# A change to a kernel

A Trainium2 kernel in raw Bass. Each change is traced through the code before it is run; then its result is given, and at the end why.

## The inputs

From the reference program:

~~~python
D_MODEL = 1024
BATCH = 1
SEQ = 512
DEPTH = 1
GRID_W = 64
CTX_LEN = 256
N_MOD = 6
DIFF_HEADS = 4
DIFF_DH = 64
DIFF_VD = 2 * DIFF_DH
ATTN_WIDTH = DIFF_HEADS * DIFF_VD
HY_WIDTH = D_MODEL - ATTN_WIDTH
HY_ORDER = 2
HY_DIRS = 2
HY_EMB_DIM = 33
HY_BANDS = (HY_EMB_DIM - 1) // 2
HY_FILTER_ORDER = 64
HY_DECAY_TARGET = 1e-2
HY_FAST_DECAY_PCT = 0.3
HY_SLOW_DECAY_PCT = 1.5
Q_COLS = DIFF_HEADS * 2 * DIFF_DH
K_COLS = Q_COLS
V_COLS = ATTN_WIDTH
HY_COLS = (HY_ORDER + 1) * HY_WIDTH
IN_COLS = Q_COLS + K_COLS + V_COLS + HY_COLS
MIX_WIDTH = ATTN_WIDTH + HY_WIDTH
D_FF = 2816
SHORT_CONV = 3
ROPE_BASE = 10000.0
QBLOCK = 128
EPS = 1e-6
F32 = jnp.float32
MEM_LEN = 256
MIX_WIDTH_2 = D_MODEL
HGRN_WIDTH = MIX_WIDTH_2 // 2
MLSTM_WIDTH = MIX_WIDTH_2 - HGRN_WIDTH
HGRN_HEADS = 4
HGRN_HEAD_DIM = HGRN_WIDTH // HGRN_HEADS
MLSTM_HEADS = 4
MLSTM_HEAD_DIM = MLSTM_WIDTH // MLSTM_HEADS
CONV_WIDTH = 5
XATTN_HEADS = 4
XATTN_HEAD_DIM = D_MODEL // XATTN_HEADS
CHUNK = 64
def setup_inputs(seed=0):
    out = dict(first_inputs(seed))
    for name, value in second_inputs(seed + 1).items():
        if name != "x":
            out[name + "_2"] = value
    return out
def setup_inputs(seed=0):
    import zlib
    import numpy as np
    out = dict(_drawn_inputs(seed))
    spreads = {}
    factors = {'norm_mix': 8.0,
     'norm_ffn': 8.0,
     'lam_q1': 8.0,
     'lam_k1': 8.0,
     'lam_q2': 3.715,
     'lam_k2': 24.747,
     'subln': 8.0,
     'hy_conv_b': 8.0,
     'hy_freq': 8.0,
     'hy_norm': 8.0,
     'ffn_conv_b': 8.0,
     'norm_xattn_2': 8.0,
     'norm_mem_2': 7.825,
     'hgrn_norm_2': 2.779,
     'mlstm_conv_b_2': 8.0,
     'mlstm_norm_2': 3.15,
     'norm_mlp_2': 6.518}
    for name, (base, spread) in spreads.items():
        noise = np.random.default_rng([zlib.crc32(name.encode()), seed]).standard_normal(out[name].shape)
        drawn = base * np.exp(spread * noise) if base else spread * noise
        out[name] = __import__('jax').numpy.asarray(drawn.astype(out[name].dtype))
    for name, factor in factors.items():
        out[name] = (out[name] * factor).astype(out[name].dtype)
    return out
~~~

## The kernel

This version passes the check below. Parts that the changes do not touch are left out, as marked.

~~~python
import math
from contextlib import ExitStack
import concourse.bass as bass
from concourse import mybir
import numpy as np
F32 = mybir.dt.float32
I32 = mybir.dt.int32
ALU = mybir.AluOpType
ACT = mybir.ActivationFunctionType
AX = mybir.AxisListType.X
P = 128
D = 1024
# ... lines 13 to 15 left out
KD = D // P
# ... lines 17 to 34 left out
LEVELS = [2, 4, 8, 16, 32, 64, 128]
# ... lines 36 to 39 left out
          ("b_in_2", 36), ("gate_b", 1), ("hgrn_norm_2", 4), ("mlstm_conv_w_2", 40), ("mlstm_conv_b_2", 8),
          ("mlstm_norm_2", 4)]
PCOL = {}
NPAR = 0
for _n, _w in PARAMS:
    PCOL[_n] = (NPAR, NPAR + _w)
    NPAR += _w
CONSTS = [("ident", 128), ("swap", 128), ("neg_t", 4)]
CCOL = {}
NCON = 0
for _n, _w in CONSTS:
    CCOL[_n] = (NCON, NCON + _w)
    NCON += _w
V_ORDER = list(range(FFT))
HY_STEPS = {0: 2, 1: 3, 2: 4, 3: 5, 4: 6, 5: 7, 7: 8, 8: 9, 9: 10, 11: 11}
HY_SPLITS = {0: [(1, 0), (1, 1)], 1: [(1, 2)], 2: [(1, 3)], 4: [(2, 0)], 5: [(2, 1)], 6: [(2, 2)], 8: [(2, 3)]}
COLUMN_SLABS = [("hy", 2), ("mod", 8), ("in2", 7), ("in2", 8)]
STEP_MOD = {13: 8, 15: 9, 16: 10, 17: 11}
O_STEPS = {6: 0, 10: 1, 14: 2, 17: 3}
NORM_O_STEPS = {7: 0, 11: 1, 15: 2, 18: 3}
SUMMED_MODS = (4, 5, 6, 7)
XQ_STEPS = [3, 5, 8, 10]
XO_SPLIT_0, XO_SPLIT_1 = 6, 15
SPECTRA = [(o, c, m) for o in range(2) for c in ("re", "im") for m in range(2)]
PROJECTIONS = ["hi", "mv", "mq", "hg", "mk", "mo"]
# ... lines 65 to 70 stand in the diff
            (2, 1): [(6, 0)], (2, 2): [(6, 1)], (2, 3): [(6, 2)], (3, 0): [(6, 3)],
            (3, 2): [(7, 0)], (3, 3): [(7, 1)], (4, 0): [(7, 2)], (4, 1): [(7, 3)],
            (4, 2): [(8, 0)], (4, 3): [(8, 1)], (5, 0): [(8, 2)], (5, 1): [(8, 3)]}
def job_plan():
    j = []
    j += ["h1", "h2", "mod_0", "h3", "mod_1"]
    j += [f"h4_0_{t}_{d}" for t in range(NT) for d in range(2)] + ["modc_0", "mod_2"]
    j += [f"h4_1_{t}_{d}" for t in range(NT) for d in range(2)] + ["modc_1", "mod_3", "modc_2"]
    for n, (o, c, m) in enumerate(SPECTRA):
        j += [f"KE{c}_{o}_{m}", f"KO{c}_{o}_{m}"]
        if n == 1:
            j += ["modc_3", "norm_x"]
    j += ["norm_ctx"]
    j += [f"k_{m}" for m in range(HEADS)] + [f"kct_{t}" for t in range(2)]
    j += ["q_0"] + [f"kc_{n}" for n in range(2)] + [f"krot_{m}" for m in range(HEADS)] + ["q_1", "modc_4", "q_2", "q_3", "modc_5"]
    j += [f"v_{t}" for t in V_ORDER[:2]] + [f"qrot_{m}" for m in range(HEADS)] + [f"v_{t}" for t in V_ORDER[2:]]
    j += ["modc_6", "hy_0", "hy_1", "modc_7"]
    for n in range(HEADS * NT + 3):
        if n < HEADS * NT:
            j += [f"s_{n // NT}_{n % NT}_{m}_{e}" for m in (1, 0) for e in range(2)]
        if n in O_STEPS and n < HEADS * NT:
            j += [f"o_{O_STEPS[n]}"]
        if 2 <= n < HEADS * NT + 2:
            j += [f"wt_{(n - 2) // NT}_{(n - 2) % NT}_{e}" for e in range(2)]
        if n in HY_STEPS:
# ... lines 96 to 168 left out
def hgrn_groups():
    out = []
    for hp in range(2):
        hs = (2 * hp, 2 * hp + 1)
        out.append([f"lv_{h}_0" for h in hs])
        for bs in LEVELS:
# ... lines 175 to 237 left out
def two_blocks(nc, io, out_dram):
# ... lines 239 to 242 left out
    split_no = split_plan(slab_list)
# ... lines 244 to 247 left out
    with ExitStack() as ctx:
# ... lines 249 to 251 left out
        def sem(name):
            if name not in sems:
                sems[name] = ctx.enter_context(nc.semaphore(name))
            return sems[name]
# ... lines 256 to 259 left out
        arena = sb("arena", [P, TILES, 512])
# ... lines 261 to 264 left out
        masks = sb("level_masks", [P, len(LEVELS), P], mybir.dt.uint8)
# ... lines 266 to 285 left out
        def tile(a):
            return arena[:, a, :]
# ... lines 288 to 344 left out
        mix_lo, mix_hi = parts("mix_lo", 62, 8), parts("mix_hi", 46, 8)
        xn, xn_lo, xn_hi = tiles(48, 8), parts("xn_lo", 48, 8), parts("xn_hi", 58, 8)
        xq_in, xq_lo, xq_hi = tiles(70, 8), parts("xq_lo", 70, 8), parts("xq_hi", 48, 8)
        mlp_hi = parts("mlp_hi", 70, 8)
        ff_lo, ff_hi = parts("ff_lo", 16, FFH[0]), parts("ff_hi", 32, FFH[0])
        ffa = [tile(28 + n) for n in range(4)]
        hx = tiles(0, 8)
        hx_hi, hx_lo = parts("hx_hi", 62, 8), parts("hx2_lo", 0, 8)
        W_hi_in2 = [parts(f"weights_hi_in2_{a}", a, 8).rearrange("p a c -> p (a c)") for a in (46, 54)]
        q2, kf, kb, Fc, Gc = (words(a, 2048) for a in (8, 12, 16, 20, 24))
        lff, lfb = words(28, 2048), words(32, 2048)
        AB = [(words(28 + 4 * i, 1024), words(30 + 4 * i, 1024)) for i in range(2)]
        S = [words(36 + 5 * i, 2560) for i in range(2)]
        masks_f = words(40, len(LEVELS) * P).rearrange("p (n t) -> p n t", t=P)
        zbuf, ebuf = [tile(36), tile(37)], [tile(38), tile(39)]
        Vh = tiles(46, 4)
        mix2 = tiles(50, 8)
        mq, mk, Vm = tiles(58, 4), tiles(70, 4), tiles(74, 4)
        mk_raw = tiles(54, 4)
        wgate = words(44, 1024).rearrange("p (k c) -> p k c", k=KD)
        wgate_hi, wgate_lo = (parts("wgate_" + n, a, 2).rearrange("p a c -> p (a c)").rearrange("p (k c) -> p k c", k=KD)
                              for n, a in (("hi", 82), ("lo", 44)))
        xg_hi = parts("xg_hi", 54, 8)
        xg_lo = [parts("xg_lo_26", 26, 6)[:, k, :] for k in range(6)] + [parts("xg_lo_14", 14, 2)[:, k, :] for k in range(2)]
        zg, reset = tile(80), tile(81)
# ... lines 370 to 376 stand in the diff
            return mD_b[h % 2] if c == "b" else [tile(24 + n) for n in range(NT)]
        m_t, m_h = tile(29), [tile(28), tile(30)]
        m_den = [tile(31), tile(22)]
        m_diag = [tile(18), tile(19)]
        br_rows, bg_rows = [[tile(8 + 2 * h + d) for d in range(2)] for h in range(HEADS - 1)], [tile(14), tile(15)]
        S2 = [tiles(32, 4), tiles(36, 4)]
        tri = words(40, 2 * P).rearrange("p (d t) -> p d t", d=2)
        mix2_lo, mix2_hi = parts("mix2_lo", 50, 8), parts("mix2_hi", 42, 8)
        memT, hm, kmem = (words(a, KD * MEM).rearrange("p (k t) -> p k t", k=KD) for a in (16, 20, 28))
        hm_lo, hm_hi = (parts(n, a, 4).rearrange("p a c -> p (a c)").rearrange("p (k t) -> p k t", k=KD)
                        for n, a in (("hm_lo", 20), ("hm_hi", 24)))
        vmem = words(32, 2 * D).rearrange("p (t e) -> p t e", t=2)
        qx = tiles(36, 8)
        xk_rows = words(58, 2 * D).rearrange("p (t e) -> p t e", t=2)
        pT = tiles(44, 2)
        pbuf = [tile(46), tile(47)]
        ao_lo, ao_hi = parts("ao_lo", 24, 8), parts("ao_hi", 16, 8)
        sq_lo, sq_hi = parts("sq_lo", 16, MH), parts("sq_hi", 32, MH)
        relu = [tile(a) for a in range(58, 62)]
        rsq = [tile(80), tile(81)]
        psum_full = sem("psum_full")
        psum_free = [sem(f"psum_free{b}") for b in range(8)]
        w_landed = [sem("w_landed0"), sem("w_landed1")]
        sq_ready, sq_used, sq_added = sem("sq_ready"), sem("sq_used"), sem("sq_added")
        rstd_ready, normed = sem("rstd_ready"), sem("normed")
# ... lines 402 to 404 left out
        def done(eng, name):
            eng.wait_ge(psum_full, jobs[name] + 1)
# ... lines 407 to 414 left out
        w_hi, w_lo = sem("w_hi"), sem("w_lo")
# ... lines 416 to 429 left out
            s = slabs[kind, n][0] % 2
            w, lo, hi = (v.rearrange("p (k c) -> p k c", k=KD)[:, :, P * m:P * m + P]
                         for v in (W[:, s, :], W_lo[:, s, :], W_lo[:, 1 - s, :]))
            return w, hi, lo
        low_parts = {key: parts(f"weights_lo_{key[0]}_{key[1]}", a, 8).rearrange("p a c -> p (a c)") for key, a in LOW_TILES.items()}
        def low(kind, n):
            return low_parts[kind, n] if (kind, n) in LOW_TILES else W_lo[:, slabs[kind, n][0] % 2, :]
        def high(kind, n):
            if kind in W_hi_in:
                return W_hi_in[kind]
            return W_hi_in2[n % 2] if kind == "in2" else W_hi[:, slabs[kind, n][0] % 2, :]
        norm_acc = {"norm_x": 50, "norm_ctx": 51, "norm_hy": 60, "norm_ffn": 80, "norm_mid": 80, "norm_mix2": 81, "norm_mem": 83, "norm_xa": 83, "norm_mlp": 83, "norm_fin": 83}
        norm_names = list(norms)
        sq_list = []
        for name, (first, n) in norms.items():
            if name == "norm_mid":
                sq_list += [(pair, k, n) for k in range(n) for pair in ("norm_mid", "norm_mix2")]
            elif name != "norm_mix2":
                sq_list += [(name, k, n) for k in range(n)]
        sq_at = {(name, k): i for i, (name, k, n) in enumerate(sq_list)}
        sq_count, c_ = [], {True: 0, False: 0}
        for name, k, n in sq_list:
            pooled = name in norm_acc
            if (0 if pooled else -1) < k < n - 1:
                c_[pooled] += 1
# ... lines 455 to 460 stand in the diff
            return None if lev in (0, 512) else (hp, 2 * lev)
        def step_last_job(hp, lev):
            return f"lv_{2 * hp + 1}_512_1" if lev == 512 else f"lv_{2 * hp + 1}_{lev}"
        block = ctx.enter_context(nc.Block())
        def rows(w, c0, n):
            return w[:, c0:c0 + n].rearrange("(k p) c -> p k c", p=P)
        @block.sync
        def _(sp):
            def load(dst, src, name):
                sp.dma_start(dst, src).then_inc(sem("ld_" + name), 16)
            load(par[:], io["params"], "par")
            load(tile(60)[0:33, :], io["pos"], "pos")
            load(w123[0:64, 0:192], io["hy_w123"], "w123")
            load(con[:], io["consts"], "con")
            load(neg_taps[:], tables["neg_taps"], "neg_taps")
            def slot_free(s):
                if s >= 2:
                    done(sp, slab_list[s - 2][2])
            def k8(s):
                return W[:, s % 2, :].rearrange("p (k c) -> p k c", k=KD)
            def put(s, dst, src):
                h = dst.shape[1] // 2
                for a, b in ((0, h), (h, dst.shape[1])):
                    sp.dma_start(dst[:, a:b], src[:, a:b]).then_inc(w_landed[s % 2], 16)
            def slab(kind, n, w, c0):
                s = slabs[kind, n][0]
                if slab_list[s - 2][:2] in LOW_TILES:
                    sp.wait_ge(w_lo, 2 * split_no[slab_list[s - 2][:2]] + 2)
# ... lines 489 to 507 left out
            for m in range(HC):
                done(sp, f"hy_{HC + m}")
                sp.dma_start(ring_columns("hy", 2, m)[0], rows(io["w_in"], 2560 + P * m, P)).then_inc(sem(f"ld_hy_columns{m}"), 16)
            for m in range(HC):
                done(sp, f"hy_{2 * HC + m}")
# ... lines 513 to 516 left out
            done(sp, f"wt_{HEADS - 1}_{NT - 1}_1")
# ... lines 518 to 552 left out
            for n in range(3, RING + 1):
                slab("in2", n, io["w_in_2"], 512 * COLUMNS[PROJECTIONS[n - 3]])
            for n in range(RING + 1, 9):
                c0 = 512 * COLUMNS[PROJECTIONS[n - 3]]
                for m in range(HC):
                    done(sp, f"{PROJECTIONS[n - 4]}_{m}")
                    sp.dma_start(ring_columns("in2", n, m)[0], rows(io["w_in_2"], c0 + P * m, P)).then_inc(sem(f"ld_columns{m}"), 16)
            sp.wait_ge(sem("gate_a"), 2)
            sp.dma_start(gate_rows[0], m_R[0:64, :]).then_inc(sem("gate_rows"), 16)
            sp.wait_ge(sem("gate_g"), 1)
            sp.dma_start(gate_rows[1], m_g[0:64, :]).then_inc(sem("gate_rows"), 16)
            done(sp, "ho_3")
# ... lines 565 to 573 left out
            done(sp, "mo_3")
# ... lines 575 to 607 left out
        def _(pe):
# ... lines 609 to 647 left out
            def split_slab(kind, n):
                pe.wait_ge(w_lo, 2 * split_no[kind, n] + 2)
# ... lines 650 to 777 left out
            for m in range(HEADS):
# ... lines 779 to 782 left out
                elif m % 2:
# ... lines 784 to 890 left out
            def up_jobs(half, u_, i, first=False):
                n0 = FFH[0] // 2 * half
                s, j0 = slabs["up", n0][0] + u_, jobs[f"up_{4 * n0}"]
                pe.wait_ge(w_lo, 2 * (split_no["up", n0] + u_ + 1) + 4 * i)
# ... lines 895 to 933 left out
            pe.wait_ge(w_lo, 2 * split_no["in2", 0] + 1)
# ... lines 935 to 937 left out
            for k in range(KD):
                if k == 4:
                    pe.wait_ge(w_lo, 2 * split_no["in2", 0] + 2)
# ... lines 941 to 945 left out
                mm(gates[:], wgate_lo[:, k, :], xg_hi[:, k, :], start=False, stop=False)
                for c, ps in zip(cols, banks):
                    mm(ps[:], w[0][:, k, c], xg_hi[:, k, :], start=k == 0, stop=False)
                    mm(ps[:], w[1][:, k, c], xg_hi[:, k, :], start=False, stop=False)
            for k in range(KD):
                operand("xg", k)
                ins = mm(gates[:], wgate_hi[:, k, :], xg_lo[k], start=False, stop=k == KD - 1)
            end(ins)
            for c, ps in zip(cols, banks):
                for k in range(KD):
                    ins = mm(ps[:], w[0][:, k, c], xg_lo[k], start=False, stop=k == KD - 1)
                end(ins)
            for n, kind in enumerate(["ff", "fb"]):
                if n:
                    w = [(h_, l_) for h_, l_ in zip(*[[v[:, k, :] for k in range(KD)] for v in split_slab("in2", 2)])]
                else:
                    pe.wait_ge(w_lo, 2 * split_no["in2", 1] + 2)
                    lo = low("in2", 1).rearrange("p (k c) -> p k c", k=KD)
                    w = [(high_parts[1][k // 4][:, k % 4, :], lo[:, k, :]) for k in range(KD)]
                for m, c in enumerate(cols):
                    ps = begin(f"{kind}_{m}")
                    for k in range(KD):
                        operand("hx", k)
                        ins = mm3(ps[:], w[k][0][:, c], w[k][1][:, c], hx_hi[:, k, :], hx_lo[:, k, :], k == 0, k == KD - 1)
                    end(ins)
# ... lines 971 to 982 stand in the diff
                    h = 2 * hp + e
                    if lev == 0:
                        b = q2[:, 512 * h:512 * h + 512]
                    if lev == 512:
                        for g in range(2):
                            ps = begin(f"lv_{h}_512_{g}")
                            for c in range(2):
                                j = 2 * g + c
                                ins = mm(ps[:, 256 * c:256 * c + 256], a[:, P * j:P * j + P],
                                         b[:, 256 * (1 - g):256 * (1 - g) + 256], start=True, stop=True)
                            end(ins)
                        continue
                    ps = begin(f"lv_{h}_{lev}")
                    for j in range(NT):
                        o = j ^ 1 if lev == 256 else j
                        ins = mm(ps[:, P * j:P * j + P], a[:, P * j:P * j + P], b[:, P * o:P * o + P], start=True, stop=True)
                    end(ins)
            def gate_columns():
                pe.wait_ge(sem("gate_a"), 2)
                ps = begin("acol")
                for t in range(NT):
                    ins = nc.tensor.transpose(ps[:, 64 * t:64 * t + 64], m_a[0:64, P * t:P * t + P], ident[0:64, 0:64])
                end(ins)
                for d, c in enumerate("fb"):
                    ps = begin(f"br_0_{c}")
                    end(mm(ps[:], ident[0:64, 32 * d:32 * d + 1].to_broadcast([64, P]), m_R[0:64, :], start=True, stop=True))
            groups = [[(hp, lev)] for hp in range(2) for lev in [0] + LEVELS]
# ... lines 1010 to 1016 stand in the diff
                        w = [(h_[:, P * m:P * m + P], l_[:, P * m:P * m + P]) for h_, l_ in w]
                else:
                    pe.wait_ge(sem("columns_lo"), HC * (3 + n - RING) + m + 1)
                    _, hi, lo = ring_columns("in2", 3 + n, m)
                    w = [(hi[:, k, :], lo[:, k, :]) for k in range(KD)]
# ... lines 1022 to 1027 stand in the diff
                        ins = mm3(ps[:], w[k][0], w[k][1], hx_hi[:, k, :], hx_lo[:, k, :], k == 0, k == KD - 1)
                end(ins)
            for n, kind in enumerate(PROJECTIONS):
                last = kind == "mo"
                for m in range(HC):
                    if not (last and m >= 2):
                        projection(n, kind, m)
                    g = level_group(n, m)
                    if g is not None:
                        for hp, lev in groups[g]:
                            level(hp, lev)
                if n % 3 == 2:
                    hp = n // 3
                    for e in range(2):
                        h = 2 * hp + e
                        for lev in LEVELS + [256]:
                            evicted(pe, f"lv_{h}_{lev}")
                        for g in range(2):
                            evicted(pe, f"lv_{h}_512_{g}")
                        for t in range(NT):
                            evicted(pe, f"hi_{t}")
                        ps = begin(f"ho_{h}")
                        for j in range(NT):
                            ins = mm(ps[:], Vh[:, j, P * h:P * h + P], S[e][:, 512 * j:512 * j + 512], start=j == 0, stop=j == NT - 1)
                        end(ins)
                    for e in range(2):
# ... lines 1054 to 1174 left out
            s0, j0, w0 = slabs["mup", 0][0], jobs["mup_0"], split_no["mup", 0]
            assert nxt[0] == j0 and MH + KD == 16
            with pe.Fori(0, MQ) as q:
                for n in range(4):
                    s = s0 + n
                    pe.wait_ge(w_lo, 2 * (w0 + n + 1) + 8 * q)
# ... lines 1181 to 1202 left out
        def _(act):
# ... lines 1204 to 1209 left out
            def split_w(kind, n, halves=(0, 1)):
                s = slabs[kind, n][0]
                act.wait_ge(w_landed[s % 2], landings(s))
                if s >= 2 and slab_list[s - 2][:2] in LOW_TILES:
                    done(act, slab_list[s - 2][2])
# ... lines 1215 to 1217 left out
            def split_columns(n, m):
                s = slabs["in2", n][0]
                if n == RING:
                    act.wait_ge(w_landed[s % 2], landings(s))
                else:
                    act.wait_ge(sem(f"ld_columns{m}"), 16 * (n - RING))
                done(act, f"{PROJECTIONS[n - 4]}_{m}")
# ... lines 1225 to 1229 left out
            def square_tile(name, k, src, width=L, scale=None):
                i = sq_at[name, k]
                if i >= 2:
                    pname, pk, pn = sq_list[i - 2]
                    if pk == pn - 1:
                        done(act, pname)
                    elif pname not in norm_acc:
                        act.wait_ge(sq_used, sq_count[i - 2])
                    elif pk:
# ... lines 1239 to 1241 left out
            def norm_squares(name, src, width=L, before=None):
                at = norm_names.index(name)
                if at and name in norm_acc:
                    done(act, norm_names[at - 1])
# ... lines 1246 to 1266 left out
            def mod_rows_out(s):
                if s in (2, 3, 8, 9):
                    done(act, f"modc_{s - 2}")
# ... lines 1270 to 1337 left out
            def weights_out(h, t):
                for n in range(2):
                    if h:
                        done(act, f"o_{h - 1}")
                    copy(wT[n][:, :, P * t:P * t + P], f"wt_{h}_{t}_{n}",
                         PS[jobs[f"wt_{h}_{t}_{n}"] % 8][:, 0:384].rearrange("p (j t) -> p j t", j=3))
            def attention_exp(n):
# ... lines 1345 to 1349 left out
                for m in (1, 0):
                    if m == 0 and n >= 2:
                        done(act, f"wt_{(n - 2) // NT}_{(n - 2) % NT}_1")
# ... lines 1353 to 1358 left out
            def split_hyena(n, m):
# ... lines 1360 to 1364 left out
                done(act, f"hy_{HC * (n - 1) + m}")
# ... lines 1366 to 1387 left out
            for o in range(2):
                for t in range(NT):
                    if o:
                        done(act, "Zim_0_3")
# ... lines 1392 to 1396 left out
            done(act, "Zim_1_3")
# ... lines 1398 to 1410 left out
            def gelu_tiles(half, i, u_, following):
# ... lines 1412 to 1419 left out
                elif following:
# ... lines 1421 to 1440 left out
            for half in range(2):
# ... lines 1442 to 1447 left out
                if half:
                    act.wait_ge(sem("ld_wgate"), 64)
                    done(act, "down_7")
# ... lines 1451 to 1456 left out
            done(act, "norm_ffn")
# ... lines 1458 to 1482 left out
            for m in range(HC):
                evicted(act, f"hq_{m}")
                q = q2[:, 512 * m:512 * m + 512]
# ... lines 1486 to 1488 left out
            def own_keys(hp):
                if hp:
                    done(act, step_last_job(0, 256))
# ... lines 1492 to 1494 left out
                for dst, src in zip(AB[0], (kf, kb)):
# ... lines 1496 to 1515 left out
            def far_out(h):
                name = f"lv_{h}_256"
                ps = full(act, name)
                if h >= 2:
                    done(act, f"ho_{h - 2}")
# ... lines 1521 to 1525 left out
                    name = f"lv_{h}_512_{g}"
                    ps = full(act, name)
                    sv = S[h % 2][:, 0:2048].rearrange("p (j t) -> p j t", j=NT)
                    free(A(sv[:, 2 * g:2 * g + 2, 256 * (1 - g):256 * (1 - g) + 256], ps[:].rearrange("p (j t) -> p j t", j=2),
                           ACT.Copy), name)
            def far_exp(hp, lev, dst, left, right, dl, dr):
                o, l, r = (v.rearrange("p (h j t) -> p h j t", h=2, j=NT)
                           for v in (dst, left[:, 1024 * hp:1024 * hp + 1024], right[:, 1024 * hp:1024 * hp + 1024]))
                def from_ref(h, j, row):
                    c = 4 * (2 * hp + h) + j
                    return A(o[:, h, j, :], l[:, h, j, :], ACT.Exp, scale=-1.0, bias=refs[:, row, c:c + 1])
                if lev == 256:
                    for h in range(2):
                        for j in (0, 2):
                            from_ref(h, j, dl)
                    return A(o[:, :, 1:4:2, :], r[:, :, 1:4:2, :], ACT.Exp)
                for h in range(2):
                    for j in (0, 1):
                        from_ref(h, j, dl + 2)
                A(o[:, :, 2, :], r[:, :, 2, :], ACT.Exp)
                for h in range(2):
                    c = 4 * (2 * hp + h) + 2
                    ins = A(o[:, h, 3, :], r[:, h, 3, :], ACT.Exp, bias=refs[:, dr, c:c + 1])
                return ins
            def decay_exp(hp, lev):
                n = steps.index((hp, lev))
# ... lines 1552 to 1557 stand in the diff
                elif lev:
                    act.wait_ge(sem("EA_ready"), near_count(hp, lev))
                    A(A_, A_, ACT.Exp).then_inc(sem("decay_A"), 1)
                    act.wait_ge(sem("EB_ready"), near_count(hp, lev))
                    A(B_, B_, ACT.Exp).then_inc(sem("decay_B"), 1)
            decay_exp(0, LEVELS[0])
            groups = [[(hp, lev)] for hp in range(2) for lev in [0] + LEVELS]
            groups = groups[:8] + [[(0, 256), (0, 512)]] + groups[8:] + [[(1, 256), (1, 512)]]
            def projection_out(n, kind, m):
                if kind in ("hi", "mv"):
                    return
                b = pc("b_in_2", 4 * COLUMNS[kind] + m)
                ps = full(act, f"{kind}_{m}")
                if kind in ("hg", "mo"):
                    if kind == "mo":
                        act.wait_ge(sem("conv_done"), HC + m + 1)
                    free(A(mix2[:, m + 4 * (kind == "mo"), :], ps[:], ACT.Identity, bias=b), f"{kind}_{m}")
                else:
                    raw_ = mk if kind == "mq" else mk_raw
                    free(A(raw_[:, m, :], ps[:], ACT.Identity, bias=b), f"{kind}_{m}")
                if kind in ("mq", "mk"):
                    o, c0 = (mq, 0) if kind == "mq" else (mk, HC)
                    evicted(act, f"{kind}_{m}")
                    if kind == "mk":
                        act.wait_ge(sem("conv_done"), HC)
                    A(o[:, m, :], raw_[:, m, :], ACT.Identity, scale=pc("mlstm_conv_w_2", 16 + c0 + m),
                      bias=pc("mlstm_conv_b_2", c0 + m)).then_inc(sem("conv_mid"), 1)
            def conv_silu(n, kind, m):
                o = mq if kind == "mq" else mk
                act.wait_ge(sem("conv_done"), 4 * (n - 2) + m + 1)
                A(o[:, m, :], o[:, m, :], ACT.Silu).then_inc(sem("mqk_ready"), 1)
            def forget_logs():
                A(m_e[0:64, :], zg[64:128, :], ACT.Abs).then_inc(sem("g_act"), 1)
                A(m_ig[0:64, :], zg[0:64, :], ACT.Copy).then_inc(sem("g_act"), 1)
                A(m_lf[0:64, :], zg[64:128, :], ACT.Copy).then_inc(sem("g_act"), 1)
                act.wait_ge(sem("g_act"), 1)
                A(m_e[0:64, :], m_e[0:64, :], ACT.Exp, scale=-1.0).then_inc(sem("g_act"), 1)
                act.wait_ge(sem("g_act"), 4)
                A(m_e[0:64, :], m_e[0:64, :], ACT.Ln, bias=1.0).then_inc(sem("g_act"), 1)
            for n, kind in enumerate(PROJECTIONS):
# ... lines 1598 to 1606 stand in the diff
                    if not (kind == "mo" and m >= 2):
                        projection_out(n, kind, m)
                    for n_, i in SPLIT_AT.get((n, m), ()):
                        if n_ < RING:
                            split_w("in2", n_, (i,))
                        else:
                            split_columns(n_, i)
                    if levels and levels[-1][1] == 512:
                        for e in range(2):
                            far_out(2 * levels[-1][0] + e)
                        if levels[-1][0] == 0:
                            own_keys(1)
                if kind == "hg":
                    for m in range(HC):
                        evicted(act, f"hg_{m}")
                        A(mix2[:, m, :], mix2[:, m, :], ACT.Silu).then_inc(sem("gate_ready"), 1)
                    log_exp_tables()
                if n % 3 == 2:
                    hp = n // 3
                    for h in (2 * hp, 2 * hp + 1):
                        if h == 3:
                            act.wait_ge(sem("gate_m"), 1)
                            A(m_g[0:64, :], m_g[0:64, :], ACT.Exp, scale=-1.0).then_inc(sem("gate_g"), 1)
                        if hp:
                            act.wait_ge(sem("ho_gated"), h - 1)
# ... lines 1632 to 1647 left out
            def decay(h, d, c):
# ... lines 1649 to 1651 left out
                else:
# ... lines 1653 to 1657 left out
                    elif h >= 2:
# ... lines 1659 to 1695 left out
            for h in range(HEADS):
# ... lines 1697 to 1715 left out
                elif h + 2 == HEADS:
# ... lines 1717 to 1753 left out
            def probs_out(h, t):
                if h:
                    done(act, f"xo_{h - 1}_1")
                copy(pT[:, :, P * t:P * t + P], f"xt_{h}_{t}",
                     PS[jobs[f"xt_{h}_{t}"] % 8][:, 0:MEM].rearrange("p (j t) -> p j t", j=2))
            for n in range(XH * NT + 3):
                if n < XH * NT:
                    name = f"xs_{n // NT}_{n % NT}"
                    act.wait_ge(sem("xmax"), n + 1)
                    if n >= 2:
                        done(act, f"xt_{(n - 2) // NT}_{(n - 2) % NT}")
# ... lines 1765 to 1814 left out
        def _(dve):
# ... lines 1816 to 1830 left out
            def split_w(kind, n, halves=(0, 1)):
                no = split_no[kind, n]
                for i in halves:
                    s, a, b = slab_halves(kind, n)[i]
                    dve.wait_ge(w_hi, 2 * no + i + 1)
                    V.tensor_tensor(low(kind, n)[:, a:b], W[:, s, a:b], high_half(kind, n, i).bitcast(F32), ALU.subtract).then_inc(w_lo, 1)
            def split_columns(n, m):
                dve.wait_ge(sem("columns_hi"), HC * (n - RING) + m + 1)
# ... lines 1839 to 1881 left out
            def mod_products(s, rows_):
                acc = mod_acc[s % 2]
                for k in rows_:
# ... lines 1885 to 1888 left out
                    if k == 0:
                        done(dve, f"modc_{s - 2}")
# ... lines 1891 to 1971 left out
            done(dve, "v_1")
# ... lines 1973 to 2036 left out
            def fold(o, c):
                z = u[:, c, :]
                if o:
                    for t in range(NT):
                        done(dve, f"zt_0_{t}")
# ... lines 2042 to 2046 left out
            for o in range(2):
                if o:
                    done(dve, "y_0_3")
# ... lines 2050 to 2099 left out
            def gate_tiles(half, i, u_, following):
# ... lines 2101 to 2103 left out
                if following is None:
                    s, no = slabs["up", n0][0] + u_ + 1, split_no["up", n0] + u_ + 1
                    for e, (a_, b_) in enumerate(((0, 2048), (2048, 4096))):
                        dve.wait_ge(w_hi, 2 * no + e + 1 + 4 * i)
                        V.tensor_tensor(W_lo[:, s % 2, a_:b_], W[:, s % 2, a_:b_], W_hi[:, s % 2, a_:b_].bitcast(F32),
                                        ALU.subtract).then_inc(w_lo, 1)
# ... lines 2110 to 2181 left out
            for name, dst in [("gates", zg)] + [(f"hq_{m}", q2[:, 512 * m:512 * m + 512]) for m in range(HC)]:
# ... lines 2183 to 2185 left out
            def own_keys(hp):
                c = slice(1024 * hp, 1024 * hp + 1024)
                A_, B_ = AB[0]
                dve.wait_ge(sem("own_keys"), 2 * hp + 2)
                V.tensor_tensor(A_, A_, B_, ALU.add).then_inc(sem("keys_added"), 1)
                link(V.tensor_tensor(kf[:, c], Fc[:, c], kf[:, c], ALU.subtract))
                link(V.tensor_tensor(kb[:, c], Gc[:, c], kb[:, c], ALU.add))
            link(V.memset(reset, 1.0))
            link(V.memset(reset.rearrange("p (j t) -> p j t", j=NT)[:, :, 0:1], 0.0))
            for d, (lf, kk, C) in enumerate(((lff, kf, Fc), (lfb, kb, Gc))):
# ... lines 2196 to 2218 left out
            def references():
                link(V.tensor_copy(refs[:, 0, :], Fc.rearrange("p (j t) -> p j t", t=P)[:, :, P - 1]))
                for d in range(2):
                    r4 = refs[:, d, :].rearrange("p (h j) -> p h j", h=HEADS)
                    r5 = refs[:, 2 + d, :].rearrange("p (h j) -> p h j", h=HEADS)
                    link(V.tensor_copy(r5[:, :, 1], r4[:, :, 1]))
                    V.tensor_tensor(r5[:, :, 0], r4[:, :, 0], r4[:, :, 1], ALU.add).then_inc(sem("refs_ready"), 1)
            steps = hgrn_steps()
            def split(a, hp, lev, own=True):
                v = a[:, 1024 * hp:1024 * hp + 1024] if own else a
                v = v.rearrange("p (n b t) -> p n b t", b=2, t=lev // 2)
                return v[:, :, 0], v[:, :, 1]
            def ref(C, d, hp, lev):
                v = C[:, 1024 * hp:1024 * hp + 1024].rearrange("p (n t) -> p n t", t=lev)
                e = lev // 2 - 1 if d == 0 else lev // 2
                return v[:, :, e:e + 1].to_broadcast([P, 1024 // lev, lev // 2])
            def exponents(hp, lev):
                n = steps.index((hp, lev))
                A_, B_ = AB[n % 2]
                if n >= 2:
                    done(dve, step_last_job(*steps[n - 2]))
                Fr, Gl = split(Fc, hp, lev)[1], split(Gc, hp, lev)[0]
                Fl, Gr = split(kf, hp, lev)[0], split(kb, hp, lev)[1]
                (Al, Ar), (Bl, Br) = split(A_, hp, lev, False), split(B_, hp, lev, False)
                V.tensor_tensor(Al, ref(Fc, 0, hp, lev), Fl, ALU.subtract)
                V.tensor_tensor(Ar, Gr, ref(Gc, 1, hp, lev), ALU.subtract).then_inc(sem("EA_ready"), 1)
                V.tensor_tensor(Bl, ref(Gc, 1, hp, lev), Gl, ALU.subtract)
                V.tensor_tensor(Br, Fr, ref(Fc, 0, hp, lev), ALU.subtract).then_inc(sem("EB_ready"), 1)
            def queries_decayed(hp, lev):
# ... lines 2248 to 2253 stand in the diff
            def near_out(hp, lev):
                for e in range(2):
                    h = 2 * hp + e
                    name = f"lv_{h}_{lev}"
                    ps = full(dve, name)
                    o = S[e].rearrange("p (j r) -> p j r", j=NT)[:, :, 0:P]
                    d_ = ps[:].rearrange("p (j t) -> p j t", j=NT)
                    if lev == 0:
                        if hp:
                            done(dve, f"ho_{h - 2}")
                        free(V.tensor_copy(o, d_), name)
                    else:
                        prev = f"lv_{h}_{0 if lev == 2 else lev // 2}"
                        evicted(dve, prev)
                        mk_ = masks[:, LEVELS.index(lev), :].unsqueeze(1).to_broadcast([P, NT, P])
                        free(V.copy_predicated(o, mk_, d_), name)
            groups = [[(hp, lev)] for hp in range(2) for lev in [0] + LEVELS]
            groups = groups[:8] + [[(0, 256), (0, 512)]] + groups[8:] + [[(1, 256), (1, 512)]]
            def projection_out(kind, m):
                if kind in ("hi", "mv"):
                    o, b = (Vh, hrow) if kind == "hi" else (Vm, mrow)
                    ps = full(dve, f"{kind}_{m}")
                    free(V.tensor_tensor(o[:, m, :], ps[:], b, ALU.add), f"{kind}_{m}")
            def convolution(kind, m):
                r_, o, c0 = (mk, mq, 0) if kind == "mq" else (mk_raw, mk, HC)
# ... lines 2279 to 2295 left out
            def splits_behind(n, m):
                at = HC * n + m - 1
                for n_, i in SPLIT_AT.get(divmod(at, HC), ()):
                    if n_ < RING:
# ... lines 2300 to 2302 left out
            exponents(0, LEVELS[0])
            queries_decayed(0, LEVELS[0])
# ... lines 2305 to 2310 left out
            for n, kind in enumerate(PROJECTIONS):
                for m in range(HC):
# ... lines 2313 to 2318 left out
                    if (n, m) == SECOND_HEADS:
                        own_keys(1)
                        exponents(1, LEVELS[0])
                    levels = groups[level_group(n, m)] if level_group(n, m) is not None else []
                    for step in levels:
                        if step_after(*step) and step_after(*step)[1] <= P:
                            exponents(*step_after(*step))
                        if step == levels[0]:
                            splits_behind(n, m)
                        scores_out()
                        if step_after(*step):
                            queries_decayed(*step_after(*step))
                        pending.append(step)
                    if not levels:
                        splits_behind(n, m)
                    if (n, m) == SECOND_HEADS:
                        queries_decayed(1, LEVELS[0])
                    projection_out(kind, m)
                    if (n, m) in CONV_AT:
                        scores_out()
                        for tap in CONV_AT[n, m]:
                            convolution(*tap)
                scores_out()
                if n == 2:
                    for h in range(2):
                        head_normed(h)
                if n == 3:
                    for h in range(2):
                        head_gated(h)
# ... lines 2348 to 2353 stand in the diff
                    o, s_ = out[r, :], src[r, :]
                    if d:
                        o, s_ = o[:, ::-1], s_[:, ::-1]
                    link(V.tensor_tensor_scan(o, one[r, :].to_broadcast([32, L]), s_, 0.0, ALU.mult, op))
            scans(m_F, m_lf, ALU.add)
            V.tensor_tensor(m_a[0:64, :], m_ig[0:64, :], m_F[0:64, :], ALU.subtract).then_inc(sem("gate_a"), 1)
            dve.wait_ge(sem("gate_a"), 1)
            scans(m_R, m_a, ALU.max)
            V.tensor_tensor(m_g[0:64, :], m_F[0:64, :], m_R[0:64, :], ALU.add).then_inc(sem("gate_m"), 1)
            V.tensor_scalar(m_R[0:64, :], m_R[0:64, :], -1.0, None, ALU.mult).then_inc(sem("gate_a"), 1)
            for m in (2, 3):
                convolution("mk", m)
            head_normed(2)
            head_gated(2)
            for t in range(NT):
                evicted(dve, f"mv_{t}")
            def head_scores(h, d, c):
                if h:
                    done(dve, f"den_{h - 1}_{c}")
                for n, j in enumerate(range(NT) if d == 0 else range(NT - 1, -1, -1)):
                    lo, hi = (P * j, L) if d == 0 else (0, P * j + P)
                    dve.wait_ge(sem("D_masked"), 8 * h + 4 * d + n + 1)
                    if h == 0 and n == 2:
                        evicted(dve, f"br_{h}_{c}")
                    elif n < 3:
# ... lines 2379 to 2460 left out
            done(dve, "xkt_1_1")
# ... lines 2462 to 2503 left out
            s0, j0, w0 = slabs["mup", 0][0], jobs["mup_0"], split_no["mup", 0]
            def mlp_part(q, last):
                for n in range(4):
# ... lines 2507 to 2509 left out
                    if not (last and n == 3):
                        s = s0 + n + 1
                        for e, (a, b) in enumerate(((0, 2048), (2048, 4096))):
                            dve.wait_ge(w_hi, 2 * (w0 + n + 1) + e + 1 + 8 * q)
                            V.tensor_tensor(W_lo[:, s % 2, a:b], W[:, s % 2, a:b], W_hi[:, s % 2, a:b].bitcast(F32),
                                            ALU.subtract).then_inc(w_lo, 1)
# ... lines 2516 to 2537 left out
        def _(pool):
# ... lines 2539 to 2555 left out
            done(pool, "KOim_1_1")
# ... lines 2557 to 2572 left out
            def split_half(kind, n, e):
                s, a, b = slab_halves(kind, n)[e]
                pool.wait_ge(w_hi, 2 * split_no[kind, n] + e + 1)
                G.tensor_tensor(W_lo[:, s, a:b], W[:, s, a:b], W_hi[:, s, a:b].bitcast(F32), ALU.subtract).then_inc(w_lo, 1)
            for e in range(2):
                split_half("out", 0, e)
            done(pool, "y_1_3")
# ... lines 2580 to 2582 left out
            for m in range(KD):
                done(pool, f"out_{m}")
# ... lines 2585 to 2593 left out
            done(pool, "ff_3")
            load(masks_f, io["masks"].rearrange("p (n t) -> p n t", t=P), "masks")
            done(pool, "fb_3")
            load(tiles(82, 2), io["bias_rows"].partition_broadcast(P).rearrange("p (a t) -> p a t", a=2), "bias_rows")
            done(pool, "ho_3")
            load(tri, io["tri"].rearrange("p (d t) -> p d t", d=2), "tri")
            loaded(pool, "tri")
            for h in range(HEADS):
                for d in range(2):
                    for n, j in enumerate(range(NT) if d == 0 else range(NT - 1, -1, -1)):
# ... lines 2604 to 2607 left out
                        elif d and h >= 2:
# ... lines 2609 to 2611 left out
            done(pool, "norm_mo_3")
# ... lines 2613 to 2619 left out
def shape_constants():
# ... lines 2621 to 2632 left out
    masks = np.zeros((P, len(LEVELS), P), f32)
    for n, b in enumerate(LEVELS):
# ... lines 2635 to 2700 left out
~~~

## The check

Each version is built for the chip and then run in the instruction-level simulator with its race detector on. The run must end, and the outputs must be finite and agree with the reference within bounds. A version can fail by a data race, a semaphore race, a deadlock, NaN or inf, wrong values, a read of memory that it has not written, or a refusal by the build. The simulator fills memory that was never written with NaN and refuses most reads of bytes that still belong to an earlier tile.

## Change 1, to the kernel above

~~~diff
--- before.py
+++ after.py
@@ -65,6 +65,7 @@
 COLUMNS = {"hi": 3, "hg": 4, "mq": 5, "mk": 6, "mv": 7, "mo": 8}
 RING = 6
 SECOND_HEADS = (3, 0)
+FAR_AT = {(4, 3): 256, (5, 0): 512}
 REFERENCES = (1, 3)
 CONV_AT = {(2, 3): [("mq", 0), ("mq", 1)], (3, 0): [("mq", 2), ("mq", 3)], (4, 3): [("mk", 0), ("mk", 1)]}
 SPLIT_AT = {(0, 1): [(4, 0)], (0, 2): [(4, 1)], (1, 1): [(5, 0)], (1, 2): [(5, 1)],
@@ -370,7 +371,7 @@
         hrow, mrow = tile(82), tile(83)
         r_mid, r_mix = tile(24), tile(25)
         ho_buf = [tile(81), tile(82)]
-        m_ig, m_e, m_lf, m_F, m_a, m_R, m_g = (tile(a) for a in (12, 8, 9, 13, 20, 21, 17))
+        m_ig, m_e, m_lf, m_F, m_a, m_R, m_g = (tile(a) for a in (23, 8, 9, 13, 20, 21, 17))
         acol = tile(16)
         mD_b = [[tile(41)] + [tile(24 + n) for n in range(NT - 1, 0, -1)], [tile(62 + n) for n in range(NT)]]
         def mD(h, c):
@@ -455,6 +456,8 @@
             sq_count.append(c_[pooled])
         def hgrn_steps():
             return [(hp, lev) for hp in range(2) for lev in [0] + LEVELS + [256, 512]]
+        def far_buffers(lev):
+            return [t[:, 0:1024] for t in ((Fc, Gc) if lev == 256 else (kf, kb))]
         def near_count(hp, lev):
             return len(LEVELS) * hp + LEVELS.index(lev) + 1
         def step_after(hp, lev):
@@ -971,12 +974,16 @@
             steps = hgrn_steps()
             def level(hp, lev):
                 n = steps.index((hp, lev))
-                if lev:
+                A, B = AB[n % 2]
+                if hp and lev > P:
+                    pe.wait_ge(sem("far_decay_A"), 1 + (lev == 512))
+                    pe.wait_ge(sem("far_B_ready"), 1 + (lev == 512))
+                    A, B = far_buffers(lev)
+                elif lev:
                     pe.wait_ge(sem("decay_A"), n - hp)
                     pe.wait_ge(sem("B_ready"), n - hp)
                 else:
                     pe.wait_ge(sem("keys_added"), hp + 1)
-                A, B = AB[n % 2]
                 for e in range(2):
                     a = A[:, 512 * e:512 * e + 512]
                     b = B[:, 512 * e:512 * e + 512]
@@ -1010,7 +1017,7 @@
             groups = groups[:8] + [[(0, 256), (0, 512)]] + groups[8:] + [[(1, 256), (1, 512)]]
             def projection(n, kind, m):
                 if 3 + n < RING:
-                    pe.wait_ge(w_lo, 2 * split_no["in2", 3 + n] + 2)
+                    pe.wait_ge(w_lo, 2 * split_no["in2", 3 + n] + 1)
                     lo = low("in2", 3 + n).rearrange("p (k c) -> p k c", k=KD)
                     w = [(high_parts[3 + n][k // 4][:, k % 4, :], lo[:, k, :]) for k in range(KD)]
                     if kind == "mq":
@@ -1022,6 +1029,8 @@
                 ps = begin(f"{kind}_{m}")
                 t = slice(P * m, P * m + P)
                 for k in range(KD):
+                    if 3 + n < RING and k == KD // 2:
+                        pe.wait_ge(w_lo, 2 * split_no["in2", 3 + n] + 2)
                     if kind in ("hi", "mv"):
                         ins = mm3(ps[:], hx_hi[:, k, t], hx_lo[:, k, t], w[k][0], w[k][1], k == 0, k == KD - 1)
                     else:
@@ -1552,6 +1561,12 @@
                 A_, B_ = AB[n % 2]
                 if lev > P:
                     act.wait_ge(sem("refs_ready"), 2)
+                    if hp:
+                        act.wait_ge(sem("EA_ready"), near_count(1, LEVELS[0]))
+                        A_, B_ = far_buffers(lev)
+                        far_exp(hp, lev, A_, kf, kb, 0, 1).then_inc(sem("far_decay_A"), 1)
+                        far_exp(hp, lev, B_, Gc, Fc, 1, 0).then_inc(sem("far_decay_B"), 1)
+                        return
                     done(act, step_last_job(*steps[n - 2]))
                     far_exp(hp, lev, A_, kf, kb, 0, 1).then_inc(sem("decay_A"), 1)
                     far_exp(hp, lev, B_, Gc, Fc, 1, 0).then_inc(sem("decay_B"), 1)
@@ -1598,9 +1613,11 @@
                 for m in range(HC):
                     if (n, m) == SECOND_HEADS:
                         decay_exp(1, LEVELS[0])
+                    if (n, m) in FAR_AT:
+                        decay_exp(1, FAR_AT[n, m])
                     levels = groups[level_group(n, m)] if level_group(n, m) is not None else []
                     for step in levels:
-                        if step_after(*step):
+                        if step_after(*step) and step_after(*step) not in ((1, 256), (1, 512)):
                             decay_exp(*step_after(*step))
                     if levels and levels[-1] == (1, 512):
                         forget_logs()
@@ -2248,6 +2265,11 @@
                 n = steps.index((hp, lev))
                 if lev == 0:
                     return
+                if hp and lev > P:
+                    dve.wait_ge(sem("far_decay_B"), 1 + (lev == 512))
+                    B_ = far_buffers(lev)[1]
+                    V.tensor_tensor(B_, B_, q2[:, 1024 * hp:1024 * hp + 1024], ALU.mult).then_inc(sem("far_B_ready"), 1)
+                    return
                 dve.wait_ge(sem("decay_B"), n - hp)
                 B_ = AB[n % 2][1]
                 V.tensor_tensor(B_, B_, q2[:, 1024 * hp:1024 * hp + 1024], ALU.mult).then_inc(sem("B_ready"), 1)
@@ -2348,6 +2370,7 @@
             dve.wait_ge(sem("g_act"), 5)
             link(V.scalar_tensor_tensor(m_lf[0:64, :], m_lf[0:64, :], 0.0, m_e[0:64, :], ALU.min, ALU.subtract))
             one = ones[:, 0:1]
+            done(dve, "lv_3_512_1")
             def scans(out, src, op):
                 for d in range(2):
                     r = slice(32 * d, 32 * d + 32)
~~~

### Trace

1. Hunks in order.
 - `FAR_AT`: new table, (4,3)→256 and (5,0)→512.
 - `m_ig` moves from tile 12 to tile 23.
 - `far_buffers(lev)`: the first 1024 words of `Fc`, `Gc` (tiles 20-21, 24-25) for 256, and of `kf`, `kb` (tiles 12-13, 16-17) for 512.
 - PE `level`: for `hp` 1 and lev 256 or 512, waits on `far_decay_A` and `far_B_ready` and reads the far buffers.
 - PE `projection`: the `w_lo` wait falls from +2 to +1, with a +2 wait at k == 4.
 - ACT `decay_exp`: a far branch for `hp` 1, run from `FAR_AT` and skipped in the step loop.
 - DVE `queries_decayed`: a far branch incrementing `far_B_ready`.
 - DVE: `done(dve, "lv_3_512_1")` before `scans`.

2. Step numbers. `steps` has ten entries per pair: (0,0) is 0, (0,512) is 9, (1,0) is 10, (1,2) is 11, (1,128) is 17. The near waits use `n - hp`. Pair 0 gives `decay_A` 7 near and 2 far increments, 9 in all; (1,2) waits for 10 and is the tenth; (1,128) waits for 16 and is the sixteenth. The removed increments 17 and 18 were awaited only at (1,256) and (1,512), which now branch away. `decay_B` and `B_ready` count the same way. The counts close.

3. New semaphores. ACT increments `far_decay_A` and `far_decay_B` once for 256 and once for 512; DVE increments `far_B_ready` once for each. The waits are `1 + (lev == 512)`, so 1 then 2, with one incrementing engine each. On DVE, (1,256) is asked for behind step (1,128) and (1,512) behind (1,256), in that order. No wait can be met by a different increment. The total number of semaphores cannot be formed, since many names are left out; growth is three.

4. Does writing `Fc[:, 0:1024]` and `Gc[:, 0:1024]` meet a reader of pair 0? Pair 0's readers include DVE `references`, `own_keys(0)` and `exponents(0, ...)`, and ACT `far_exp(0, ...)`. ACT waits `EA_ready` for `near_count(1, 2)` = 7 + 0 + 1 = 8. DVE gives 7 increments for pair 0, and the eighth is in `exponents(1, LEVELS[0])`, after all those DVE reads in its queue. The Trainium skill's PSUM page states that the ScalarE and VectorE queues are strict FIFO. The ACT reads are earlier on ACT itself. PE reads none of these buffers for pair 0; it reads `AB` and, at level 0, `q2`. Closed.

5. The same question for `kf[:, 0:1024]` and `kb[:, 0:1024]`: the readers are `own_keys(0)`, `exponents(0, ...)` and `far_exp(0, ...)`, behind the same wait. Are pair 1's inputs complete? `own_keys(1)` on DVE rewrites `kf[:, 1024:2048]` and `kb[:, 1024:2048]` immediately before `exponents(1, LEVELS[0])`, so value 8 covers it. The Vector page warns that DRAIN gives no data visibility, but this is a cross-engine wait on a later instruction's completion, and its first operand read follows that semaphore. `refs_ready` 2 is waited too.

6. Does a far destination overlap its own sources? `far_exp` reads columns 1024-2047 of `kf`, `kb`, `Gc`, `Fc` for pair 1 and writes columns 0-1023. Building 256 in `Fc`/`Gc` leaves the pair 1 halves for 512, which are read again at (5,0). The view `(h j t)` is 2·4·128 = 1024 words, matching the destination. No overlap.

7. Before PE reads: A is ordered by `far_decay_A`, whose increment is on the last activation of `far_exp`. B goes ACT → `far_decay_B` → DVE multiply by `q2[:, 1024:2048]` → `far_B_ready` → PE. The multiply works in place on equal views with both inputs at partition 0. Legal, and ordered.

8. Who overwrites the far buffers before PE finishes? `m_F` is tile 13, `m_a` 20, `m_R` 21, `m_g` 17. All are first written from `scans(m_F, ...)` on, behind `done(dve, "lv_3_512_1")`, the last PE job that reads them. `acol` (16), the `br` rows and the `mD` tiles (24-27) follow `gate_a`, hence that wait as well. The removed overlap was `m_ig` in tile 12: ACT writes it in `forget_logs`, before PE's read of `kf` for 512. Moving it is necessary.

9. Is tile 23 free? It is `Fc` columns 1536-2047, head 3. DVE readers include `exponents(1, ...)`; the last, `Br` at 128, is covered by `EB_ready` 14, which ACT waits in `decay_exp(1, 128)`. ACT's own last read is `far_exp(1, 512)` at (5,0). `forget_logs` runs at the group ending in (1,512). The body of `level_group` is left out. `FAR_AT` is tested before the levels in the same trip, so even at (5,0) the exponential precedes `forget_logs`. `m_ig` is read by the subtract into `m_a`, after `g_act` 5. `hm` at 20-23 belongs to the memory phase and shares tiles with `m_a` and `m_R`, which live longer than `m_ig`.

10. The other `forget_logs` targets lose an ACT wait, `done(act, step_last_job(*steps[n - 2]))`. Do tiles 8 and 9 still follow the readers of `q2` for heads 0 and 1? DVE `queries_decayed(0, 512)` precedes the eighth `EA_ready`, and PE's level 0 precedes `step_last_job(0, 256)`, which ACT waits in `own_keys(1)`. Both remain.

11. Deadlock? DVE's wait for `far_decay_B` 1 needs ACT at the start of (4,3), and 2 needs the start of (5,0). On the way ACT needs `mk` projections from PE, and `conv_done` 4 from the `mq` convolutions at (2,3) and (3,0), both earlier on DVE. `far_exp` itself waits only for `EA_ready` 8 and `refs_ready`. For the new `done`, PE reaches `lv_3_512_1` after DVE's `far_B_ready` 2, which is inside DVE's loop and before that wait. `mo_0` and `mo_1` need `conv_done` 5 and 6, given at (4,3); the last two `mk` convolutions after the scans serve `mo_2` and `mo_3`, which are outside the level loop. No cycle in the printed lines; ACT's exact `conv_silu` places are left out.

12. The split wait. For n = 0, 1, 2 the slabs are 3, 4, 5. `SPLIT_AT` orders half 0 then half 1 for slab 4 at (0,1), (0,2) and slab 5 at (1,1), (1,2). Each half increments `w_lo` once. Is half 0 k = 0..3? `high_parts[3 + n][k // 4]` divides by four k, and the `in2` slab 0 loop waits the same way at k == 4. The low half follows `w_hi`, so the high half exists as well. The +2 wait precedes k = 4 and hence `end(ins)`, which orders all later PE reads. Closed.

13. No fault is left standing. The riskiest new access is ACT's overwrite of pair 0's `Fc`/`kf` halves together with their later reuse as gate tiles; `act.wait_ge(sem("EA_ready"), near_count(1, LEVELS[0]))` and `done(dve, "lv_3_512_1")` close it. What remains is the unseen placement in `level_group`. The forecast is a pass.

Verdict before the run: it passes the check (chance of passing: 86 in 100).

### Result

The version failed with a data race.

~~~text
RaceCondition: Single-core race (core 0)
WRITE(arena) without proper synchronization with prior op READ(arena) which is Activation instruction #591, but this WRITE is only synchronized with Activation instructions through #579.
Prior Instruction I-8447 : ACT Activation out=[dt.float32@arena_set+8448:[[43008, 128], [512, 2], [1, 128]]] in=[dt.float32@arena_set+11520:[[43008, 128], [512, 2], [1, 128]], 0, 1, 0] func=ActivationFunctionType.Exp 
Current Instruction I-8467 : ACT Activation out=[dt.float32@arena_set+11776:[[43008, 64], [1, 512]]] in=[dt.float32@arena_set+40960:[[43008, 64], [1, 512]], 0, 1, 0] func=ActivationFunctionType.Copy  update:S[g_act]++1
~~~

## Why change 1 failed

Another version passed the same check. Against the failing version:

~~~diff
--- before.py
+++ after.py
@@ -1602,6 +1602,7 @@
                 act.wait_ge(sem("conv_done"), 4 * (n - 2) + m + 1)
                 A(o[:, m, :], o[:, m, :], ACT.Silu).then_inc(sem("mqk_ready"), 1)
             def forget_logs():
+                act.wait_ge(sem("far_decay_B"), 2)
                 A(m_e[0:64, :], zg[64:128, :], ACT.Abs).then_inc(sem("g_act"), 1)
                 A(m_ig[0:64, :], zg[0:64, :], ACT.Copy).then_inc(sem("g_act"), 1)
                 A(m_lf[0:64, :], zg[64:128, :], ACT.Copy).then_inc(sem("g_act"), 1)
~~~

`I-8447` reads offset 11520, which is tile 22 plus 256 words. `Fc` begins at 20·512 = 10240, so this is `Fc` column 1280. Its second block, 512 words on, is offsets 12032 to 12159, inside tile 23 (11776 to 12287). The output, 8448, is `kb` column 256. It is therefore `A(o[:, :, 2, :], r[:, :, 2, :], ACT.Exp)` in `far_exp(1, 512)` for `far_decay_B`.

`I-8467` copies offset 40960, tile 80 (`zg`), to 11776. That is `A(m_ig[0:64, :], zg[0:64, :], ACT.Copy)`, with `m_ig` now on tile 23. The write overlaps the read on 64 partitions. Both are Activation instructions; the write is ordered only through #579, while the read is #591. The message supplies the rule: for two Activation instructions, queue position alone does not count as an order.

With `m_ig` on tile 12 this pair did not overlap: pair 1's calls read columns from 1024 up.

The repair `act.wait_ge(sem("far_decay_B"), 2)` waits for the last activation of that `far_exp`, so it cures what the check reports. On a chip harm is unlikely: the Trainium skill gives ScalarE a strict FIFO queue and one SBUF read port. Its measured same-engine staleness is read-after-write, and this write after a read was not run on a chip.

The trace in hindsight. Step 9 went wrong. It found the right pair, "ACT's own last read is `far_exp(1, 512)`", then closed it with "the exponential precedes `forget_logs`". That is issue order on one queue, taken as completion without looking for a wait.

The printed `forget_logs` opens with three activations and no wait: its first, `act.wait_ge(sem("g_act"), 1)`, follows the copies. The kernel itself shows the rule elsewhere: the same function waits on `g_act`, an ACT semaphore, before ACT rereads `m_e`, and `evicted(act, f"{kind}_{m}")` stands before a reread in `projection_out`. The change's own `far_decay_B` was awaited only by DVE.

Step 4 leaned on the same argument, "The ACT reads are earlier on ACT itself". That case does hold, but through `far_out`: `full(act, name)` on the `lv_{h}_512_{g}` jobs follows pair 0's `decay_A` and `B_ready`. Step 13 then named the wrong riskiest access.

To carry over. When a buffer is moved onto bytes that the same ScalarE queue has just read, find a semaphore wait or an explicit drain between the read and the new write, because this race detector does not accept ScalarE's queue order.
